# A change to a kernel

A Trainium2 kernel in raw Bass. Each change is traced through the code before it is run; then its result is given, and at the end why.

## The inputs

From the reference program:

~~~python
D_MODEL = 1024
BATCH = 1
SEQ = 512
DEPTH = 1
CONV_CH = D_MODEL // 2
CONV_WIDTH = 31
MLA_HEADS = 8
QK_NOPE = D_MODEL // 16
QK_ROPE = D_MODEL // 32
V_DIM = D_MODEL // 16
Q_LORA = 3 * D_MODEL // 8
KV_LORA = D_MODEL // 4
N_BRANCH = 2
IN_COLS = 2 * CONV_CH + Q_LORA + KV_LORA + QK_ROPE + N_BRANCH * D_MODEL
MEM_LEN = 256
X_HEADS = 4
X_HEAD_DIM = D_MODEL // 8
D_FF = 4 * D_MODEL
Q_BLOCK = 128
ROPE_THETA = 10000.0
EPS = 1e-6
CHUNK = 128
A_WIDTH = D_MODEL
A_GROUPS = 8
A_GROUP_DIM = A_WIDTH // A_GROUPS
N_HEADS = 16
HEAD_DIM = 64
B_WIDTH = N_HEADS * HEAD_DIM
DILATED_PATTERNS = ((128, 1), (512, 4), (2048, 16))
BLOCK = 128
N_BRANCHES = 2
NEG_INF = -1e30
IN_COLS_2 = 3 * A_WIDTH + 4 * B_WIDTH + N_BRANCHES * D_MODEL
_drawn_inputs = setup_inputs
def setup_inputs(seed=0):
    out = dict(first_inputs(seed))
    for name, value in second_inputs(seed + 1).items():
        if name != "x":
            out[name + "_2"] = value
    return out
def setup_inputs(seed=0):
    import zlib
    import numpy as np
    out = dict(_drawn_inputs(seed))
    spreads = {}
    factors = {'norm_mix_g': 6.6,
     'conv_b': 3.83,
     'conv_ln_g': 6.507,
     'conv_ln_b': 7.825,
     'q_norm_g': 8.0,
     'kv_norm_g': 8.0,
     'norm_xattn_g': 8.0,
     'norm_mem_g': 8.0,
     'norm_mlp_g': 8.065,
     'final_norm_g': 2.682,
     'b_s_2': 8.232,
     'g_v_2': 25.124}
    for name, (base, spread) in spreads.items():
        noise = np.random.default_rng([zlib.crc32(name.encode()), seed]).standard_normal(out[name].shape)
        drawn = base * np.exp(spread * noise) if base else spread * noise
        out[name] = __import__('jax').numpy.asarray(drawn.astype(out[name].dtype))
    for name, factor in factors.items():
        out[name] = (out[name] * factor).astype(out[name].dtype)
    return out
~~~

## The kernel

This version passes the check below. Parts that the changes do not touch are left out, as marked.

~~~python
from contextlib import ExitStack
import numpy as np
import concourse.bass as bass
from concourse import mybir
F32 = mybir.dt.float32
F32R = mybir.dt.float32r
I32 = mybir.dt.int32
ALU = mybir.AluOpType
ACT = mybir.ActivationFunctionType
AX_X = mybir.AxisListType.X
P = 128
S = 512
D = 1024
# ... lines 14 to 20 left out
HEADS = 8
# ... lines 22 to 24 left out
FF = 4096
EPS = 1e-6
BIG = 1e30
PAIRS = 8
# ... lines 29 to 40 left out
PHASES = [("latent", 6, 6), ("conv", 8, 8), ("mvalues", 1, 0), ("heads", 28, 28), ("mla_out", 4, 8), ("conv_out", 4, 8),
# ... lines 42 to 44 left out
CHUNK0, JOB0, NCHUNKS, NJOBS = {}, {}, 0, 0
for _name, _c, _j in PHASES:
    CHUNK0[_name], JOB0[_name] = NCHUNKS, NJOBS
# ... lines 48 to 63 left out
SPLITS = [("mix", 8, 0), ("q", 3, 1), ("kv", 2, 1), ("xattn", 8, 0), ("mlp", 8, 0), ("raw", 8, 0),
# ... lines 65 to 69 left out
COUNTS = {n: (c, j) for n, c, j in PHASES}
# ... lines 71 to 74 left out
HEAD_TAPS = (2, 2, 4, 6)
NCONST = 4 + 16
SEL_MADE = 7
# ... lines 78 to 83 stand in the diff
class Idx:
    def __init__(self, static, per=0, i=None):
        self.static, self.per, self.i = static, per, i
    def __add__(self, k):
        return Idx(self.static + k, self.per, self.i)
    def times(self, m, k=0):
        v = self.static * m + k
        return v if self.i is None else v + (self.per * m) * self.i
    def v(self):
        return self.times(1)
    def half(self):
        assert self.per % 2 == 0
        return self.static // 2 if self.i is None else self.static // 2 + (self.per // 2) * self.i
    def slot(self, m):
        assert self.per % m == 0
        return self.static % m
def build(nc, a, out):
    ctx = ExitStack()
    with ctx:
        def sem(name):
            return ctx.enter_context(nc.semaphore(name))
# ... lines 105 to 110 left out
        tr = [bank("tr0"), bank("tr1")]
# ... lines 112 to 160 left out
        wh = sb("wh", [P, 4, 1024], F32R)
        wl = sb("wl", [P, 4, 1024], F32R)
        raw = sb("raw", [P, 2, 1024])
# ... lines 164 to 170 left out
        consts = sb("consts", [P, NCONST])
# ... lines 172 to 189 left out
        bias = sb("bias", [P, S])
# ... lines 191 to 193 left out
        dist = trig
        eps, eps4 = small[:, 0:1], small[:, 1:2]
        std, rstd = small[:, 4:8], small[:, 8:12]
# ... lines 197 to 200 left out
        xnmax, xden, xrden = small[:, 32:40], small[:, 40:48], small[:, 48:56]
# ... lines 202 to 222 left out
        nlog = sb("nlog", [P, S])
# ... lines 224 to 226 left out
        ws, bsb = ya[:, PAIRS - 1, 0:P], ya[:, PAIRS - 1, P:2 * P]
# ... lines 228 to 231 left out
        gate_std, gate_rstd, gate_sq = small[:, 32:36], small[:, 36:40], small[:, 40:48]
# ... lines 233 to 236 left out
        AV_BANKS = ((sc[0], sc[1], sc[2], ob), (lin[0], lin[1], tr[0], tr[1]))
        AV_WORK = ((ta, tb), (te, bias))
# ... lines 239 to 249 stand in the diff
        chunk_entered = sem("chunk_entered")
        lin_ready = sem("lin_ready")
        lin_freed = [sem("lin0_freed"), sem("lin1_freed")]
        pool_made, table_made = sem("pool_made"), sem("table_made")
# ... lines 254 to 256 left out
        trig_arg, trig_made = sem("trig_arg"), sem("trig_made")
        sq_made, sq_summed = sem("sq_made"), sem("sq_summed")
        std_made, rstd_made, diag_made, bc_ready = (sem(n) for n in ("std_made", "rstd_made", "diag_made", "bc_ready"))
# ... lines 260 to 266 stand in the diff
        scores_ready, logits_made, probs_made = sem("scores_ready"), sem("logits_made"), sem("probs_made")
        rden_made, o_high, o_low = sem("rden_made"), sem("o_high"), sem("o_low")
        mean_ready, centred = sem("mean_ready"), sem("centred")
        y_norm, y_tanh, y_made, y_high, y_low = (sem(n) for n in ("y_norm", "y_tanh", "y_made", "y_high", "y_low"))
# ... lines 271 to 278 stand in the diff
        x1_made = sem("x1_made")
        g_square, g_poly, g_tanh = sem("gelu_square"), sem("gelu_poly"), sem("gelu_tanh")
        rbc_made = sem("rbc_made")
# ... lines 282 to 285 left out
        keys_placed = sem("keys_placed")
        qk_high = sem("queries_keys_high")
        h_added = sem("h_added")
# ... lines 289 to 303 stand in the diff
        ob_ready, yb_made, yb_high, yb_low = (sem(n) for n in ("ob_ready", "yb_made", "yb_high", "yb_low"))
        ya_high, ya_low = sem("ya_high"), sem("ya_low")
        fin_copied, fin_normed, stored = sem("fin_copied"), sem("fin_normed"), sem("stored")
# ... lines 307 to 313 left out
        def now(eng, v):
            return v if isinstance(v, int) else eng.snap(eng.to_reg(v))
        def phase(name, per_c=0, per_j=0, i=None):
            return Idx(CHUNK0[name], per_c, i), Idx(JOB0[name], per_j, i)
# ... lines 318 to 321 left out
        def chain(eng, s):
            done = [0]
            def step(ins):
                done[0] += 1
                ins.then_inc(s, 1)
                eng.wait_ge(s, done[0])
# ... lines 328 to 334 left out
        WIDTH = {"q": QLORA, "kv": KVLORA, "conv": CONV}
# ... lines 336 to 354 left out
        def jobs_of(g):
            at = 2 + 7 * g
            return (at, at + 1, at + 2) + ((at + 5, at + 6) if g < PAIRS - 1 else (at + 3, at + 4))
# ... lines 358 to 363 left out
        def _(sp):
            def view(w):
                return w.rearrange("(k p) m -> p k m", p=P)
            def place(c, k, m):
                at = now(sp, (c + -1).v())
# ... lines 369 to 374 stand in the diff
                sp.dma_start(place(c, k, m), src).then_inc(raw_landed[c.slot(2)], 16)
            def load_rope(c, w, first, rope, k):
                half = ROPE // 2
                src, second, front = (view(w)[:, :, bass.ds(now(sp, at), n)] for at, n in
                                      ((first, 96), (rope + half, half), (rope, half)))
                dst = place(c, k, P)
                sp.dma_start(dst[:, :, 0:96], src).then_inc(raw_landed[c.slot(2)], 16)
                sp.dma_start(dst[:, :, 96:96 + half], second).then_inc(swapped_landed, 16)
                sp.dma_start(dst[:, :, 96 + half:P], front).then_inc(swapped_landed, 16)
            def stream(name, w, first, k, m):
                with sp.Fori(0, COUNTS[name][0] // 4) as i:
                    c, _ = phase(name, 4, 0, i)
                    for n in range(4):
                        load(c + n, w, first + m * n + (m * 4) * i, k, m)
# ... lines 389 to 394 left out
            sp.wait_ge(x_landed[QT - 1], 16)
            for m in range(1, 5):
                if m == 2:
                    sp.dma_start(crows[:], a["conv_w"][0]).then_inc(taps_landed, 16)
                    sp.dma_start(consts[:], a["shape_consts"]).then_inc(consts_landed, 16)
# ... lines 400 to 409 left out
            def load_heads(c, heads, first, last):
                dst = place(c, 2, 64 * (heads.stop - heads.start)).rearrange("p k (n e) -> p k n e", e=64)
                for k, landed in ((0, raw_landed[c.slot(2)]), (1, second_landed)):
                    sp.dma_start(dst[:, k, :, :], w_ukv[:, k, heads, first:last]).then_inc(landed, 16)
# ... lines 414 to 426 left out
            for m in range(4):
                if m == 3:
                    sp.wait_ge(y_tanh, CT)
                    sp.dma_start(memtok[:], a["mem"][0].rearrange("(q p) n -> p q n", p=P)).then_inc(mem_landed, 16)
# ... lines 431 to 440 left out
            for half in range(2):
                stream(f"up{half}", a["w_mlp1"][0], half * FF // 2, DT, P)
                with sp.Fori(0, 4) as i:
                    c, _ = phase(f"down{half}", 4, 0, i)
                    for m in range(4):
                        first = half * FF // 2 + (m % 2) * D
# ... lines 447 to 458 left out
            for i in range(PAIRS):
                for m, first in zip(jobs_of(i), (0, 2, 6, 7, 8)):
                    if first == 7:
# ... lines 462 to 464 left out
                        sp.wait_ge(mix_read, i + 1)
                        sp.dma_start(ws, weights).then_inc(gating_landed, 16)
                        sp.dma_start(bsb, biases).then_inc(gating_landed, 16)
# ... lines 468 to 470 left out
            sp.wait_ge(yb_made, PAIRS)
            sp.dma_start(out_gain, a["g_final_2"].partition_broadcast(P)).then_inc(gain_landed, 16)
            c, _ = phase("w_out2")
            for m in range(8):
                n, k = 512 * (m // 4), 2 * (m % 4)
                src = view(a["w_out_2"][0])[:, k:k + 2, n:n + 512]
                sp.dma_start(place(c + m, 2, 512), src).then_inc(raw_landed[(c + m).slot(2)], 16)
            for q in range(QT):
                for n in range(2):
                    sp.wait_ge((fin_scaled_scalar, fin_scaled_vector)[n], q + 1)
                    sp.dma_start(out[0][q * P:(q + 1) * P, 512 * n:512 * n + 512], fin[:, q, 512 * n:512 * n + 512])\
                        .then_inc(stored, 16)
            sp.wait_ge(stored, 16 * 2 * QT)
        @block.gpsimd
        def _(pool):
            step = chain(pool, pool_steps)
# ... lines 487 to 492 left out
            def add_squares(name):
                n = NTOK.get(name, S)
                for f in range(1, NTILES[name]):
                    s_ = SQ0[name] + f
                    pool.wait_ge(sq_made, s_ + 1)
# ... lines 498 to 504 left out
            pool.tensor_tensor(conv_total[:], acc[:, 0, :], acc[:, 1, :], ALU.add).then_inc(conv_added, 1)
            for t in range(2, CT):
                pool.wait_ge(tap_done, (t + 1) * (TAPS + 1))
                pool.wait_ge(conv_added, t - 1)
                pool.tensor_tensor(conv_total[:], conv_total[:], acc[:, t, :], ALU.add).then_inc(conv_added, 1)
# ... lines 510 to 513 left out
            step(pool.iota(dint, [[-1, S]], base=S - P, channel_multiplier=1))
            pool.tensor_copy(dist[:], dint).then_inc(pool_made, 1)
            add_squares("mlp")
            pool.wait_ge(table_made, 1)
            pool.affine_select(out=nlog[:], in_=nlog[:], compare_op=ALU.is_ge, fill=BIG, base=S - P,
# ... lines 519 to 522 left out
            pool.wait_ge(sums_cleared, 2)
            with pool.Fori(0, DT) as f:
                for n, (total, part) in enumerate(((sum_h, ta), (sum_x1, tb))):
# ... lines 526 to 537 stand in the diff
                at = slice(k * w + m * P, k * w + (m + 1) * P)
                ins = pe.matmul(o, wh[:, slot, at], xh_, start=start, stop=False)
                if enter:
                    ins.then_inc(chunk_entered, 1)
                pe.matmul(o, wh[:, slot, at], xl_, start=False, stop=False)
                return pe.matmul(o, wl[:, slot, at], xh_, start=False, stop=stop)
            def open_job(j):
                wait(pe, lin_freed[j.slot(2)], j.half())
                return lin[j.slot(2)]
# ... lines 547 to 552 stand in the diff
                    if k in between:
                        between[k]()
                    ins = products(o, c.slot(4), k, 0, xh_[:, k, :], xl_[:, k, :], k == 0, k == rows - 1, P, k == 0)
                ins.then_inc(lin_ready, 1)
            def two_jobs(c, j, xh_, xl_, before=None, between=None):
                wait(pe, lo_made, (c + 1).v())
                for m in range(2):
                    if m and between is not None:
                        between()
                    o = open_job(j + m)[:]
                    for k in range(4):
                        if before is not None and m == 0:
# ... lines 565 to 578 left out
            def sum_total(name):
                pe.wait_ge(std_made, NORM_NO[name])
                pe.wait_ge(sq_added, ADD0[name] + NTILES[name] - 1)
                if name in PARTS:
                    pe.wait_ge(total_split, SPLIT[name])
                    spread(tr[1], name).then_inc(sq_summed, 1)
# ... lines 585 to 593 left out
            def broadcast(name):
# ... lines 595 to 599 left out
                pe.matmul(tr[0][:, 0:n], ones[:], te[:, 0:n], start=True, stop=True).then_inc(bc_ready, 1)
# ... lines 601 to 655 left out
            for q in range(QT):
                if q == QT - 1:
                    pe.wait_ge(vecs_landed, 16 * len(VECS))
                    pe.transpose(tr[0][:, 0:NVEC], vrows[0:NVEC, :], ident[0:NVEC, 0:NVEC]).then_inc(vec_ready, 1)
                pe.wait_ge(x_landed[q], 16)
                pe.wait_ge(xn_made, q + 1)
# ... lines 662 to 667 left out
            for m in range(6):
# ... lines 669 to 683 left out
                if m == 1:
                    pe.wait_ge(vec_copied, 2)
                    pe.wait_ge(deviations_placed, 1)
                    pe.wait_ge(xt_copied, H_COPIED[6])
                    spread(tr[0], "deviations").then_inc(deviations_spread, 1)
# ... lines 689 to 850 left out
            def token_products(c, m, q, ready):
                bank = AV_BANKS[m // 4][q]
                slot, tok = (c + m).slot(4), slice(q * P, (q + 1) * P)
                for k in range(2):
                    f, at = 2 * (m % 4) + k, slice(512 * k, 512 * k + 512)
                    if ready is values_ready and m < 4 and q == 0:
                        pe.wait_ge(u_low, U0["raw"] + f + 1)
# ... lines 858 to 865 left out
            for m in range(8):
                pe.wait_ge(lo_made, (c + m + 1).v())
# ... lines 868 to 880 left out
            for m in range(6):
                pe.wait_ge(lo_made, (c + m + 1).v())
# ... lines 883 to 886 left out
            for q in range(QT):
                for m in (6, 7):
                    pe.wait_ge(lo_made, (c + m + 1).v())
# ... lines 890 to 903 left out
            def pair(g):
# ... lines 905 to 912 left out
                def turn_mixing():
                    pe.wait_ge(ws_masked, g + 1)
                    wait(pe, logits_made, n1.times(4, 1))
                    pe.transpose(tr[0][:, 0:P], ws, ident[:]).then_inc(wst_ready, 1)
                def mix():
                    pe.wait_ge(atok_placed, g + 1)
# ... lines 919 to 923 left out
                value, gate, late_gate, first, second = jobs_of(g)
# ... lines 925 to 944 left out
            pe.wait_ge(lo_made, (c + 1).v())
            pe.wait_ge(yb_low, PAIRS)
# ... lines 947 to 950 left out
            pe.wait_ge(lo_made, (c + 2).v())
            branch_products(1, range(0, 7), 7)
            pe.wait_ge(yb_low, PAIRS + 1)
# ... lines 954 to 975 left out
            for m in range(6):
                pe.wait_ge(lo_made, (c + m + 1).v())
# ... lines 978 to 982 left out
            for q in range(QT):
                for m in (6, 7):
                    pe.wait_ge(lo_made, (c + m + 1).v())
                    token_rows(m, q)
        @block.scalar
        def _(act):
            for q in range(QT):
                act.dma_start(xtok[:, q, :], a["x"][0][q * P:(q + 1) * P, :]).then_inc(x_landed[q], 16)
            act.dma_start(raw[:, 0, :].rearrange("p (k m) -> p k m", k=DT),
                          a["w_in"][0].rearrange("(k p) m -> p k m", p=P)[:, :, 2 * CONV:2 * CONV + P])\
                .then_inc(raw_landed[0], 16)
            def split(c):
                if c.i is None and c.static >= NCHUNKS:
                    return
                size = chunk_size(c.static)
                v = 16 * (c.static // 2 + 1)
                act.wait_ge(raw_landed[c.slot(2)], v if c.i is None else v + (8 * c.per) * c.i)
                if size == 3 * P or c.static == CHUNK0["latent"] + 5:
                    unit, at = divmod(c.static - CHUNK0["heads"], 7)
                    v = 32 if size != 3 * P else 64 + 32 * (2 * unit + at // 4)
                    act.wait_ge(swapped_landed, v if c.i is None else v + (8 * c.per) * c.i)
                if size == 2 * P:
                    act.wait_ge(second_landed, 32 + 16 * ((c.static - CHUNK0["heads"]) // 7))
                elif c.static == CHUNK0["mvalues"]:
# ... lines 1007 to 1012 stand in the diff
            def to(j, dst, func, rows=slice(0, P), n=S, **kw):
                act.activation(dst, read(j)[rows, 0:n], func, **kw).then_inc(lin_freed[j.slot(2)], 1)
# ... lines 1015 to 1024 left out
            def norm_std(name):
# ... lines 1026 to 1028 left out
                if name in SPREAD:
                    act.activation(SPREAD[name][:], tr[1][:], ACT.Identity if name == "mlp" else ACT.Sqrt, bias=eps,
                                   scale=1.0 / WIDTH.get(name, D)).then_inc(std_made, 1)
                    return
                n = NTOK.get(name, S) // P
                act.activation(std[:, 0:n], tr[1][:, 0:n], ACT.Sqrt, bias=eps,
                               scale=1.0 / WIDTH.get(name, D)).then_inc(std_made, 1)
            def norm_high(name, dst):
                for f in range(SPLIT_TILES[name]):
                    u = U0[name] + f
                    act.wait_ge(u_made, NORMED0[name] + f + 1)
                    act.activation(dst[:, f, :], (tc, td)[u % 2][:], ACT.Copy).then_inc(u_high, 1)
            def gain_high(dst, src, gain):
                act.activation(dst, src, ACT.Identity, scale=gain).then_inc(u_high, 1)
# ... lines 1043 to 1048 left out
            def o_split(f, at):
                wait(act, ob_ready, f.times(1, 1))
                act.activation(oh[:, at, :], ob[:], ACT.Copy).then_inc(o_high, 1)
            act.wait_ge(start_made, 2)
            act.activation(small[:, 2:3], eps, ACT.Sqrt)
            def x_deviation(q):
                act.wait_ge(xsq_made, q + 1)
                act.activation(std[:, q:q + 1], x_sq[:, q:q + 1], ACT.Sqrt, bias=eps, scale=1.0 / D)\
                    .then_inc(x_std if q < QT - 1 else std_made, 1)
# ... lines 1058 to 1062 left out
            def keep_normed(f):
                act.wait_ge(u_low, U0["mix"] + f + 1)
                act.activation(h[:, f, :], XN_BANKS[f][:], ACT.Copy).then_inc(xt_copied, 1)
# ... lines 1066 to 1090 left out
            act.activation(PARTS["kv"][0], TOTAL.get("kv", sq_total)[:, 0:S], ACT.Copy).then_inc(total_split, 1)
# ... lines 1092 to 1103 left out
            def weights(n, p):
# ... lines 1105 to 1107 left out
                act.activation((pa[:, 896:1280], pb[:])[p], sc[2][:, 0:384], ACT.Copy).then_inc(turned_act, 1)
            def probabilities(n):
                exps(Idx(n))
                act.wait_ge(rden_made, n + 1)
                for q in range(QT):
                    at = logit[:, LOFF[q]:LOFF[q] + KEYS[q]]
                    act.activation(at, at, ACT.Copy, scale=rden[:, q:q + 1]).then_inc(probs_scaled, 1)
# ... lines 1115 to 1124 left out
            for u in range(HEADS // 2):
# ... lines 1126 to 1128 left out
                act.activation(kt[0:64, :], read(j + 1)[0:64, :], ACT.Copy).then_inc(keys_placed, 1)
                act.activation(td[0:64, :], read(j + 1)[64:128, :], ACT.Copy).then_inc(lin_freed[(j + 1).slot(2)], 1)
# ... lines 1131 to 1153 left out
            for t in range(CT + 1):
                if t < CT:
# ... lines 1156 to 1158 left out
                    act.activation((ta, tb)[t % 2][:], y, ACT.Tanh, bias=hb[:, t:t + 1], scale=0.5).then_inc(y_tanh, 1)
# ... lines 1160 to 1200 left out
            def x_exps(hd):
                for q in range(QT):
# ... lines 1203 to 1205 left out
                    act.activation(xp[:, hd % 2, q, :], b[:, (q % 2) * MEM:(q % 2 + 1) * MEM], ACT.Exp,
                                   bias=xnmax[:, k:k + 1], scale=minus_rstd[:, q:q + 1], accum_out=xden[:, k:k + 1]).then_inc(xp_made, 1)
# ... lines 1208 to 1257 left out
            for half in range(2):
                with act.Fori(1 - half, 4) as i:
                    up(half, i)
                with act.Fori(0, 4) as i:
                    c, _ = phase(f"down{half}", 4, 2, i)
                    for m in range(2):
                        split(c + (2 * m + 2))
                        split(c + (2 * m + 3))
                        if half == 1:
                            f = Idx(m, 2, i)
                            grown, added = now(act, f.times(1, DT + 1)), now(act, f.times(2, 1))
# ... lines 1269 to 1283 left out
            def av_take(n, q):
                k = 4 * n + q
                act.wait_ge(av_ready, k + 1)
                act.activation(av_slot(n, q), AV_BANKS[n][q][:].rearrange("p (g d) -> p g d", g=4), ACT.Copy,
                               scale=rstd[:, q:q + 1]).then_inc(av_taken, 1)
# ... lines 1289 to 1302 left out
            def normed_high(*tiles):
                for f in tiles:
                    act.wait_ge(u_made, NORMED0["second"] + f + 1)
                    act.activation(vh[:, f, :], (tc, td)[(U0["second"] + f) % 2][:], ACT.Copy).then_inc(u_high, 1)
            def value_take(n, q):
                act.wait_ge(values_ready, 4 * n + q + 1)
                act.activation(gb[:, 4 * n:4 * n + 4, q * P:(q + 1) * P],
                               AV_BANKS[n][q][:].rearrange("p (g d) -> p g d", g=4), ACT.Copy,
                               scale=rstd[:, q:q + 1]).then_inc(values_taken, 1)
# ... lines 1312 to 1317 left out
            act.activation(std[:], final_sq[:], ACT.Sqrt, bias=eps).then_inc(std_made, 1)
# ... lines 1319 to 1353 left out
            act.wait_ge(gate_total, 1)
            act.activation(gate_std, gate_sq[:, 0:QT], ACT.Sqrt, bias=eps4, scale=1.0 / D).then_inc(gate_std_made, 1)
            c, j = phase("pairs")
            def queries_and_keys(g):
                at = query_job(g)
                act.activation(qh[:], read(j + at)[:], ACT.Copy, scale=DILATED_Q_SCALE).then_inc(qk_high, 1)
                split(c + (at + 3))
                act.activation(kh[:], read(j + (at + 1))[:], ACT.Copy).then_inc(qk_high, 1)
                split(c + (at + 4))
            queries_and_keys(0)
            for i in range(PAIRS):
                g, n0, n1 = Idx(i), Idx(HEADS + 2 * i), Idx(HEADS + 2 * i + 1)
                value, gate, late_gate, first, second = jobs_of(i)
# ... lines 1367 to 1371 left out
                act.activation(ta[:], read(j + gate)[:], ACT.Tanh, scale=0.5).then_inc(silu_tanh, 1)
                split(c + (gate + 3))
                evacuated(act, j + gate)
                act.activation(ta[:], read(j + late_gate)[:], ACT.Tanh, scale=0.5).then_inc(silu_tanh, 1)
# ... lines 1376 to 1378 left out
                act.activation(wst[:], tr[0][:, 0:P], ACT.Copy).then_inc(wst_placed, 1)
                if i < PAIRS - 1:
                    queries_and_keys(i + 1)
                act.wait_ge(atok_placed, i + 1)
# ... lines 1383 to 1388 left out
                act.activation(ybh[:, i, :], tc[:], ACT.Copy).then_inc(yb_high, 1)
# ... lines 1390 to 1394 left out
            for m in range(DT):
# ... lines 1396 to 1398 left out
                act.activation(vh[:, m, :], ya[:, m, :], ACT.Copy).then_inc(ya_high, 1)
            c, _ = phase("proj_a")
            act.wait_ge(ya_low, DT)
            for m in range(DT):
                split(c + (m + 2))
                act.wait_ge(m_made, DT + m + 1)
                act.activation(uh[:, m, :], (tc, td)[m % 2][:], ACT.Copy).then_inc(m_high, 1)
# ... lines 1406 to 1422 left out
            for q in range(QT):
                row_squares(1, q)
                act.wait_ge(row_squared, QT + q + 1)
                act.activation(std[:, q:q + 1], row_sq[:, QT + q:QT + q + 1], ACT.Sqrt, bias=row_sq[:, q:q + 1],
                               scale=1.0 / D).then_inc(row_std, 1)
                act.wait_ge(row_gained, q + 1)
                act.wait_ge(row_rstd, q + 1)
                act.activation(fin[:, q, 0:512], fin[:, q, 0:512], ACT.Copy, scale=rstd[:, q:q + 1])\
                    .then_inc(fin_scaled_scalar, 1)
        @block.vector
        def _(dve):
            step = chain(dve, vector_steps)
# ... lines 1435 to 1444 stand in the diff
            def freed(ins, j):
                ins.then_inc(lin_freed[j.slot(2)], 1)
            def low(dst, whole, high, high_sem, k, low_sem):
                dve.wait_ge(high_sem, k)
                dve.tensor_tensor(dst, whole, high.bitcast(F32), ALU.subtract).then_inc(low_sem, 1)
            def norm_rstd(name, dst=rstd):
                k, n = NORM_NO[name], NTOK.get(name, S) // P
                dve.wait_ge(std_made, k + 1)
                dve.reciprocal(dst[:, 0:n], std[:, 0:n]).then_inc(rstd_made, 1)
# ... lines 1454 to 1469 left out
            def split_total(name, total):
                high, low_ = PARTS[name]
                step(dve.tensor_copy(high, total))
                dve.tensor_tensor(low_, total, high.bitcast(F32), ALU.subtract).then_inc(total_split, 1)
            def norm_spread(name):
                k, rows = NORM_NO[name], SPREAD[name]
                dve.wait_ge(std_made, k + 1)
                dve.reciprocal(rows[:], rows[:]).then_inc(rstd_made, 1)
# ... lines 1478 to 1492 left out
            def gain_low(dst, src, gain, high, k):
                dve.wait_ge(u_high, k)
                dve.scalar_tensor_tensor(dst, src, gain, high.bitcast(F32), ALU.mult, ALU.subtract).then_inc(u_low, 1)
            def maxima(n, ready=scores_ready, banks=SECOND, scored=None):
                for q in range(QT):
# ... lines 1498 to 1501 left out
                    dve.tensor_tensor_reduce(logit[:, LOFF[q]:LOFF[q] + KEYS[q]], banks[q][:, o:o + KEYS[q]],
                                             bias[:, S - KEYS[q]:S], 1.0, 3e38, ALU.add, ALU.min,
                                             nmax[:, q:q + 1]).then_inc(logits_made, 1)
            for k, s_ in enumerate((logits_made, mix_read, yb_low, ya_made,
                                    hsq_added)):
                dve.memset(small[:, 64 + k:65 + k], 0.0).then_inc(s_, 1)
# ... lines 1508 to 1515 left out
            for o in (64, 96):
                dve.tensor_tensor(sel[64:128, o:o + 32], ident[64:128, 64:96], ident[64:128, 96:128], ALU.add)\
                    .then_inc(start_made, 1)
# ... lines 1519 to 1526 stand in the diff
                    dve.wait_ge(rstd_made, 1)
                dve.wait_ge(x_landed[q], 16)
                dve.tensor_scalar(xn[:, q, :], xtok[:, q, :], rstd[:, q:q + 1], None, ALU.mult).then_inc(xn_made, 1)
# ... lines 1530 to 1534 left out
            dve.tensor_copy(cols[:], tr[0][:, 0:NVEC]).then_inc(vec_copied, 1)
# ... lines 1536 to 1544 left out
            def rope_arguments():
# ... lines 1546 to 1556 left out
                step(dve.scalar_tensor_tensor(tmp, ang, -1.0, ang, ALU.mult, ALU.max))
                step(dve.tensor_scalar(tmp, tmp, c_b, c_c, ALU.mult, ALU.add))
                dve.scalar_tensor_tensor(ang, ang, c_a, tmp, ALU.mult, ALU.add).then_inc(trig_arg, 1)
            c, j = phase("latent")
            for m in range(6):
# ... lines 1562 to 1564 left out
                if m == 0:
                    dve.wait_ge(vec_ready, 2)
                    dve.tensor_copy(taps[:].rearrange("p (t w) -> p t w", t=CT),
                                    tr[1][:, 0:CT * 32].rearrange("p (t w) -> p t w", t=CT)[:, :, 0:TAPS])\
                        .then_inc(vec_copied, 1)
                    diagonal_parts("deviations", std, deviations_placed)
                if m == 2:
# ... lines 1572 to 1578 stand in the diff
            dve.tensor_tensor(PARTS["kv"][1], TOTAL.get("kv", sq_total)[:, 0:S], PARTS["kv"][0].bitcast(F32), ALU.subtract)\
                .then_inc(total_split, 1)
            for m in range(3):
# ... lines 1582 to 1585 left out
            def tap(t, w):
                zt, at = z[:, t, w:w + S], (acc[:, t, :], te[:])[w % 2]
                tap_ = taps[:, TAPS * t + w:TAPS * t + w + 1]
                if w == 0:
                    return dve.tensor_scalar(at, zt, tap_, col("conv_b", t), ALU.mult, ALU.add)
                if w == 1:
                    return dve.tensor_scalar(at, zt, tap_, None, ALU.mult)
                return dve.scalar_tensor_tensor(at, zt, tap_, at, ALU.mult, ALU.add)
# ... lines 1594 to 1609 left out
            for m in range(1, 8):
# ... lines 1611 to 1615 left out
                if m % 2:
# ... lines 1617 to 1621 left out
                    dve.scalar_tensor_tensor(zt, th, 1.0, zt, ALU.add, ALU.mult).then_inc(z_made, 1)
# ... lines 1623 to 1629 left out
            def head(n, j, chunks):
# ... lines 1631 to 1636 left out
                dve.reciprocal(rden, den).then_inc(rden_made, 1)
# ... lines 1638 to 1698 left out
            def merge(f, j, mine, other, base):
# ... lines 1700 to 1702 left out
                dve.tensor_tensor((tc, td)[f % 2][:], mine[:, f, :], other[:, f, :], ALU.add).then_inc(m_made, 1)
# ... lines 1704 to 1714 left out
            for m in range(4):
# ... lines 1716 to 1718 left out
                if m == 2:
                    dve.wait_ge(std_made, NORM_NO["mem"] + 1)
                    dve.reciprocal(mem_rstd, std[:, 0:2]).then_inc(rstd_made, 1)
            merge_low(DT - 1, 0)
            c, j = phase("w_out")
            for m, (kind, n) in enumerate(W_ORDER):
# ... lines 1725 to 1729 left out
                for f in MEM_TURNS.get(m, {}).values():
                    dve.wait_ge(mem_high, f + 1)
                    dve.scalar_tensor_tensor(meml[:, f, :], sc[f % 3][:, 0:MEM], col("norm_mem_g", f),
                                             memh[:, f, :].bitcast(F32), ALU.mult, ALU.subtract).then_inc(mem_low, 1)
                if kind == "w":
                    add_to_h(n, j + m, 0.5)
                else:
                    dve.wait_ge(xk_high, n + 1)
                    freed(dve.tensor_tensor(xkl[:, n, :], read(j + m)[:, 0:MEM], xk[:, n, :].bitcast(F32), ALU.subtract),
                          j + m)
            def x_maxima(hd):
# ... lines 1741 to 1757 stand in the diff
            def x_copied(hd):
                for b in range(2):
                    dve.wait_ge(xpt_act, 2 * hd + b + 1)
                    at = slice(256 * b, 256 * b + 256)
                    dve.tensor_tensor(X_TURNED_LOW[hd][:, :, at], tr[b][:].rearrange("p (k q) -> p k q", k=2),
                                      X_TURNED[hd][:, :, at].bitcast(F32), ALU.subtract).then_inc(xpt_dve, 1)
            def x_query_low(hd):
                dve.wait_ge(xq_high, hd + 1)
                j = phase("xq")[1] + hd
                freed(dve.scalar_tensor_tensor(xql[:, hd, :], read(j)[:], CROSS_Q_SCALE, xq[:, hd, :].bitcast(F32),
                                               ALU.mult, ALU.subtract), j)
# ... lines 1769 to 1772 left out
            for m in range(XH):
                lower(c + (m + 2))
                if m == 1:
                    norm_rstd("xattn")
                    dve.tensor_scalar(minus_rstd, rstd, -1.0, None, ALU.mult).then_inc(minus_made, 1)
# ... lines 1778 to 1789 left out
            for q in range(2):
                dve.wait_ge(xv_high, q + 1)
                dve.tensor_tensor(xvl[:, q, :], lin[q][:], xv[:, q, :].bitcast(F32), ALU.subtract).then_inc(xv_placed, 1)
# ... lines 1793 to 1825 left out
            for half in range(2):
# ... lines 1827 to 1830 left out
                with dve.Fori(0, 4) as i:
                    c, j = phase(f"down{half}", 4, 2, i)
                    for m in range(2):
# ... lines 1834 to 1839 left out
                        dve.tensor_tensor(at, part[:], at, ALU.add).then_inc(h_added, 1)
                        if half == 1:
                            dve.wait_ge(u_high, f.times(1, U0["raw"] + 1))
# ... lines 1843 to 1845 left out
                if half == 0:
# ... lines 1847 to 1860 left out
                    dve.tensor_tensor(nlog[:], rbc[:], bias[:], ALU.add).then_inc(table_made, 1)
# ... lines 1862 to 1870 left out
            dve.tensor_tensor(rstd, rstd, final_rstd, ALU.mult).then_inc(token_rstd, 1)
# ... lines 1872 to 1875 left out
            dve.tensor_copy(rbc[:], tr[0][:]).then_inc(rbc_made, 1)
            dve.wait_ge(rbc_made, 1)
            def bend(j, k):
                dve.wait_ge(g_square, k)
                dve.scalar_tensor_tensor(tb[:], ta[:], 1.0 / GELU_A, read(j)[:], ALU.add, ALU.mult).then_inc(g_poly, 1)
# ... lines 1881 to 1892 left out
            def av_poly_(n, q):
# ... lines 1894 to 1897 left out
                dve.scalar_tensor_tensor(poly[:].rearrange("p (g d) -> p g d", g=4),
                                         square[:].rearrange("p (g d) -> p g d", g=4), 1.0 / GELU_A,
                                         av[:, 4 * n:4 * n + 4, q * P:(q + 1) * P], ALU.add, ALU.mult).then_inc(av_poly, 1)
# ... lines 1901 to 1939 left out
                av_gelu(1, q)
                if q > 1:
                    lower(c + (q + 7))
# ... lines 1943 to 1956 stand in the diff
                dve.wait_ge(rden_made, n.times(1, 1))
                for q in range(QT):
                    p = logit[:, LOFF[q]:LOFF[q] + KEYS[q]]
                    dve.tensor_scalar(p, p, rden[:, q:q + 1], None, ALU.mult).then_inc(probs_scaled, 1)
            def turn_blocks(n, p, *parts):
# ... lines 1962 to 1967 left out
                if 3 in parts:
                    ins.then_inc(blocks_turned, 1)
                    dve.wait_ge(blocks_turned, (n + (1 - HEADS)).v())
            c, j = phase("pairs")
# ... lines 1972 to 1982 left out
            def weighed(i, late_gate):
                dve.wait_ge(ob_ready, HEADS // 2 + 1 + i)
# ... lines 1985 to 1989 left out
            for i in range(PAIRS):
                g, n0, n1 = Idx(i), Idx(HEADS + 2 * i), Idx(HEADS + 2 * i + 1)
                value, gate, late_gate, first, second = jobs_of(i)
# ... lines 1993 to 2008 left out
                dve.tensor_tensor(atok[:], av[:, i, :].rearrange("p (q d) -> p q d", q=QT),
                                  gate_rstd.unsqueeze(2).broadcast_to([P, QT, P]), ALU.mult).then_inc(atok_placed, 1)
# ... lines 2011 to 2029 left out
                dve.scalar_tensor_tensor(ta[:].rearrange("p (q t) -> p q t", q=QT),
                                         tr[1][:].rearrange("p (q t) -> p q t", q=QT),
                                         cols[:, bass.ds(COL["g_v_2"] + i, 1)], bsb.unsqueeze(1).broadcast_to([P, QT, P]),
                                         ALU.mult, ALU.add).then_inc(mix_read, 1)
# ... lines 2034 to 2067 left out
            def add_rows(n, q):
# ... lines 2069 to 2072 left out
                dve.scalar_tensor_tensor(at, bank[:], 0.5, at, ALU.mult, ALU.add).then_inc(rows_added, 1)
# ... lines 2074 to 2088 left out
            for q in range(QT):
                add_rows(1, q)
                dve.wait_ge(row_std, q + 1)
                dve.reciprocal(rstd[:, q:q + 1], std[:, q:q + 1]).then_inc(row_rstd, 1)
# ... lines 2093 to 2122 left out
~~~

## The check

Each version is built for the chip and then run in the instruction-level simulator with its race detector on. The run must end, and the outputs must be finite and agree with the reference within bounds. A version can fail by a data race, a semaphore race, a deadlock, NaN or inf, wrong values, a read of memory that it has not written, or a refusal by the build. The simulator fills memory that was never written with NaN and refuses most reads of bytes that still belong to an earlier tile.

## Change 1, to the kernel above

~~~diff
--- before.py
+++ after.py
@@ -78,6 +78,9 @@
 ROUND = 1.5 * 2.0 ** 23
 TWO_PI = (6.28125, 0.00193500518798828125, 2 * np.pi - 6.28125 - 0.00193500518798828125)
 TWO_PI = tuple(float(v) for v in TWO_PI)
+def added_chunk(c):
+    k = c.static - CHUNK0["pairs"]
+    return k if c.i is None and 0 <= k < COUNTS["pairs"][0] and k % 2 else None
 def chunk_size(c):
     k = c - CHUNK0["heads"]
     return 1024 if not 0 <= k < COUNTS["heads"][0] else (3 * P, 2 * P, 1024, 1024, 3 * P, 1024, 1024)[k % 7]
@@ -239,11 +242,12 @@
         mem_landed, vecs_landed, taps_landed, consts_landed = (
             sem(n + "_landed") for n in ("mem", "vecs", "taps", "consts"))
         total_split = sem("total_split")
+        minus_high_made = sem("minus_high_made")
+        low_added = [sem("low0_added"), sem("low1_added")]
         x_landed = [sem(f"x{q}_landed") for q in range(QT)]
         xsq_made = sem("xsq_made")
-        deviations_placed, deviations_spread, h_restored = (
-            sem(n) for n in ("deviations_placed", "deviations_spread", "h_restored"))
-        x_std, x_rstd, xn_made = sem("x_std"), sem("x_rstd"), sem("xn_made")
+        deviations_placed, deviations_spread = sem("deviations_placed"), sem("deviations_spread")
+        x_std, xn_made = sem("x_std"), sem("xn_made")
         raw_landed = [sem("raw0_landed"), sem("raw1_landed")]
         swapped_landed, gating_landed = sem("swapped_landed"), sem("gating_landed")
         hi_made, lo_made = sem("hi_made"), sem("lo_made")
@@ -260,7 +264,6 @@
         u_made, u_high, u_low = sem("u_made"), sem("u_high"), sem("u_low")
         kr_ready, kr_placed = sem("kr_ready"), sem("kr_placed")
         z_made, tap_done = sem("z_made"), sem("tap_done")
-        bias_made = sem("bias_made")
         second_scores_ready = sem("second_scores_ready")
         probs_scaled, turned_ready = sem("probs_scaled"), sem("turned_ready")
         turned_act, blocks_turned = sem("turned_copied_scalar"), sem("blocks_turned")
@@ -271,8 +274,8 @@
         m_made, m_high, m_low = sem("merged_made"), sem("merged_high"), sem("merged_low")
         mt_ready = sem("mt_ready")
         xv_ready, xv_placed = sem("xv_ready"), sem("xv_placed")
-        xs_ready, xmax_made, xp_made, xrden_made, xp_scaled = (
-            sem(n) for n in ("xs_ready", "xmax_made", "xp_made", "xrden_made", "xp_scaled"))
+        xs_ready, xmax_made, xp_made, xp_scaled = (
+            sem(n) for n in ("xs_ready", "xmax_made", "xp_made", "xp_scaled"))
         xpt_ready, xpt_act, xpt_dve = sem("xpt_ready"), sem("xpt_copied_scalar"), sem("xpt_copied_vector")
         xo_ready, xo_high, xo_low = sem("xo_ready"), sem("xo_high"), sem("xo_low")
         f_sq, f_high, f_low = sem("f_sq"), sem("f_high"), sem("f_low")
@@ -289,15 +292,15 @@
         memsq_made, mem_scaled = sem("memsq_made"), sem("mem_rows_scaled")
         sums_cleared, minus_made = sem("sums_cleared"), sem("minus_made")
         hsq_made, hsq_added = sem("hsq_made"), sem("hsq_added")
-        xmin_made, mem_high, mem_low = sem("xmin_made"), sem("mem_high"), sem("mem_low")
+        mem_high, mem_low = sem("mem_high"), sem("mem_low")
         fin_scaled_vector, fin_scaled_scalar = sem("fin_scaled_vector"), sem("fin_scaled_scalar")
         sq_added, conv_added = sem("sq_added"), sem("conv_added")
         added_summed = sem("added_summed")
         av_ready, av_taken, av_square, av_poly, av_tanh, av_made, av_summed = (
             sem(n) for n in ("av_ready", "av_taken", "av_square", "av_poly", "av_tanh", "av_made", "av_summed"))
         token_rstd = sem("token_rstd")
-        gate_total, gate_std_made, gate_rstd_made, atok_placed = (
-            sem(n) for n in ("gate_total", "gate_std_made", "gate_rstd_made", "atok_placed"))
+        gate_total, gate_std_made, atok_placed = (
+            sem(n) for n in ("gate_total", "gate_std_made", "atok_placed"))
         ws_masked, wst_ready, wst_placed = sem("ws_masked"), sem("wst_ready"), sem("wst_placed")
         mix_ready, mix_read, ya_made = sem("mix_ready"), sem("mix_read"), sem("ya_made")
         silu_tanh, gate_prod = sem("silu_tanh"), sem("gate_prod")
@@ -369,6 +372,9 @@
                 if not isinstance(at, int):
                     sp.wait_ge(lo_made, 1)
                 wait(sp, lo_made, at)
+                added = added_chunk(c + -2)
+                if added is not None:
+                    sp.wait_ge(low_added[added // 2 % 2], 16 * (added // 4 + 1))
                 return raw[:, c.slot(2), 0:k * m].rearrange("p (k m) -> p k m", k=k)
             def load(c, w, first, k, m):
                 src = view(w)[:, :, bass.ds(now(sp, first), m)]
@@ -526,12 +532,23 @@
                     pool.wait_ge(hsq_made, 2 * f + (n + 1))
                     pool.wait_ge(hsq_added, 2 * f + n + 1)
                     pool.tensor_tensor(total[:], total[:], part[:], ALU.add).then_inc(hsq_added, 1)
-            with pool.Fori(0, PAIRS) as i:
-                at = now(pool, 32 * i + 32)
-                pool.wait_ge(table_made, 1)
-                pool.wait_ge(gating_landed, at)
+            def add_raw(k):
+                c = CHUNK0["pairs"] + k
+                pool.wait_ge(minus_high_made, k // 2 + 1)
+                pool.dma_start(wl[:, c % 4, :], raw[:, c % 2, :], accum_op=ALU.add).then_inc(low_added[k // 2 % 2], 16)
+            pool.wait_ge(table_made, 1)
+            done = 1
+            for i in range(PAIRS):
+                first = jobs_of(i)[3]
+                while done < first:
+                    add_raw(done)
+                    done += 2
+                pool.wait_ge(gating_landed, 32 * i + 32)
                 pool.affine_select(out=ws, in_=ws, compare_op=ALU.is_ge, fill=0.0, base=0, pattern=[[-1, P]],
                                    channel_multiplier=1).then_inc(ws_masked, 1)
+            while done < COUNTS["pairs"][0]:
+                add_raw(done)
+                done += 2
         @block.tensor
         def _(pe):
             def products(o, slot, k, m, xh_, xl_, start, stop, w, enter):
@@ -547,6 +564,9 @@
             def job(c, j, rows, xh_, xl_, n=S, before=None, between={}):
                 o = open_job(j)[:, 0:n]
                 wait(pe, lo_made, (c + 1).v())
+                added = added_chunk(c)
+                if added is not None:
+                    pe.wait_ge(low_added[added // 2 % 2], 16 * (added // 4 + 1))
                 for k in range(rows):
                     if before is not None:
                         before(k)
@@ -1007,6 +1027,9 @@
                     act.wait_ge(second_landed, 16)
                 wait(act, chunk_entered, (c + -2).v())
                 act.activation(wh[:, c.slot(4), 0:size], raw[:, c.slot(2), 0:size], ACT.Copy).then_inc(hi_made, 1)
+                if added_chunk(c) is not None:
+                    act.activation(wl[:, c.slot(4), :], raw[:, c.slot(2), :], ACT.Copy, scale=-1.0)\
+                        .then_inc(minus_high_made, 1)
             def read(j):
                 act.wait_ge(lin_ready, (j + 1).v())
                 return lin[j.slot(2)]
@@ -1435,10 +1458,13 @@
             def lower(c):
                 if c.i is None and c.static >= NCHUNKS:
                     return
+                if added_chunk(c) is not None:
+                    return
                 size = chunk_size(c.static)
                 dve.wait_ge(hi_made, (c + 1).v())
                 dve.tensor_tensor(wl[:, c.slot(4), 0:size], raw[:, c.slot(2), 0:size],
-                                  wh[:, c.slot(4), 0:size].bitcast(F32), ALU.subtract).then_inc(lo_made, 1)
+                                  wh[:, c.slot(4), 0:size].bitcast(F32), ALU.subtract)\
+                    .then_inc(lo_made, 2 if added_chunk(c + 1) is not None else 1)
             def read(j):
                 dve.wait_ge(lin_ready, (j + 1).v())
                 return lin[j.slot(2)]
@@ -1519,8 +1545,7 @@
             def x_normed(q):
                 if q < QT - 1:
                     dve.wait_ge(x_std, q + 1)
-                    dve.reciprocal(rstd[:, q:q + 1], std[:, q:q + 1]).then_inc(x_rstd, 1)
-                    dve.wait_ge(x_rstd, q + 1)
+                    step(dve.reciprocal(rstd[:, q:q + 1], std[:, q:q + 1]))
                 else:
                     dve.wait_ge(std_made, 1)
                     dve.reciprocal(rstd[:, q:q + 1], std[:, q:q + 1]).then_inc(rstd_made, 1)
@@ -1572,7 +1597,7 @@
                     dve.wait_ge(deviations_spread, 1)
                     dve.wait_ge(xt_copied, DT)
                     for f in range(DT):
-                        dve.tensor_tensor(h[:, f, :], h[:, f, :], tr[0][:], ALU.mult).then_inc(h_restored, 1)
+                        dve.tensor_tensor(h[:, f, :], h[:, f, :], tr[0][:], ALU.mult)
                 if m == 3:
                     norm_spread("q")
             dve.wait_ge(total_split, 1)
@@ -1741,17 +1766,14 @@
                 for b in range(2):
                     dve.wait_ge(xs_ready, 2 * hd + b + 1)
                     s_, k = X_BANKS[hd % 2][b], 4 * (hd % 2) + 2 * b
-                    dve.tensor_reduce(xnmax[:, k:k + 2], s_[:].rearrange("p (q k) -> p q k", q=2), AX_X, ALU.min)\
-                        .then_inc(xmin_made, 1)
-                    dve.wait_ge(xmin_made, 2 * hd + b + 1)
+                    step(dve.tensor_reduce(xnmax[:, k:k + 2], s_[:].rearrange("p (q k) -> p q k", q=2), AX_X, ALU.min))
                     dve.tensor_tensor(xnmax[:, k:k + 2], xnmax[:, k:k + 2], rstd[:, 2 * b:2 * b + 2], ALU.mult)\
                         .then_inc(xmax_made, 1)
             def x_scale(hd):
                 for b in range(2):
                     k = 4 * (hd % 2) + 2 * b
                     dve.wait_ge(xp_made, 4 * hd + 2 * b + 2)
-                    dve.reciprocal(xrden[:, k:k + 2], xden[:, k:k + 2]).then_inc(xrden_made, 1)
-                    dve.wait_ge(xrden_made, 2 * hd + b + 1)
+                    step(dve.reciprocal(xrden[:, k:k + 2], xden[:, k:k + 2]))
                     p_ = xp[:, hd % 2, 2 * b:2 * b + 2, :]
                     dve.tensor_tensor(p_, p_, xrden[:, k:k + 2].unsqueeze(2).broadcast_to([P, 2, MEM]), ALU.mult)\
                         .then_inc(xp_scaled, 1)
@@ -1943,14 +1965,11 @@
             dve.wait_ge(av_summed, 2 * QT)
             dve.tensor_tensor(gate_sq[:, 0:QT], gate_sq[:, 0:QT], gate_sq[:, QT:2 * QT], ALU.add).then_inc(gate_total, 1)
             dve.wait_ge(gate_std_made, 1)
-            dve.reciprocal(gate_rstd, gate_std).then_inc(gate_rstd_made, 1)
-            dve.wait_ge(gate_rstd_made, 1)
+            step(dve.reciprocal(gate_rstd, gate_std))
             dve.wait_ge(pool_made, 4)
             def mask(n, k):
                 dve.wait_ge(logits_made, n.times(4, 1))
-                dve.scalar_tensor_tensor(bias[:], dist[:], consts[:, bass.ds(4 + k, 1)], nlog[:], ALU.mult, ALU.add)\
-                    .then_inc(bias_made, 1)
-                dve.wait_ge(bias_made, (n + (1 - HEADS)).v())
+                step(dve.scalar_tensor_tensor(bias[:], dist[:], consts[:, bass.ds(4 + k, 1)], nlog[:], ALU.mult, ALU.add))
             def scale_probs(n):
                 wait(dve, probs_made, n.times(4, 4))
                 dve.reciprocal(rden, den).then_inc(rden_made, 1)
~~~

### Trace

1. Diff in order.
- `added_chunk` names the odd chunks of phase "pairs", but only when `c.i is None`.
- New semaphores are `minus_high_made` and `low_added[0..1]`. Removed are `h_restored`, `x_rstd`, `bias_made`, `xrden_made`, `xmin_made` and `gate_rstd_made`.
- SP `place` gains a `low_added` wait for chunk c-2.
- The Pool `Fori` becomes a Python loop with `add_raw`, an accumulating DMA from `raw[c%2]` into `wl[c%4]`.
- PE `job` gains a `low_added` wait.
- ACT `split` also writes `wl` with scale -1.
- DVE `lower` skips odd pairs chunks and adds 2 to `lo_made` on the even ones.
- Five DVE increment-and-wait pairs become `step`, and the `h` restore loses its increment.

2. Count of chunks. `jobs_of(0)` = (2,3,4,7,8). `jobs_of(7)` has at = 51 and gives (51,52,53,54,55). The pairs jobs are 0..55, and with one 1024-wide chunk each the phase has 56 chunks, the last of them odd. Let C be `CHUNK0["pairs"]`. C's own parity does not matter, since the buffers use absolute c on both sides.

3. Does `lo_made` keep its total? `lower(C+0)` adds 2, giving C+2; `lower(C+1)` returns at once. `lower(C+54)` moves it from C+54 to C+56, and `lower(C+55)` returns. Chunk C-1 has an even successor and adds 1. The totals agree. The meaning changes: `lo_made >= C+56` now holds before chunk C+55 has been split at all. Every user of that value needs the second wait.

4. PE on k=1: `lo_made >= C+2`, then `low_added[0] >= 16`. On k=3 it is `low_added[1] >= 16`, on k=5 `low_added[0] >= 32`, on k=55 (55//2=27, sem 1, 55//4+1=14) 224. Sem 1 carries k=3,7,...,55, 14 DMAs, 224. The values match. `wh` of an odd chunk is covered as well: `minus_high_made` comes from the ACT instruction after the one that writes `wh`, and the Trainium skill gives ScalarE a strict FIFO.

5. Can two DMAs share one `low_added` semaphore in flight, the hazard the Trainium skill's DMA page describes? k=5 needs `minus_high_made >= 3`. Its split waits for `chunk_entered` at C+3, so k=2 has entered, and PE runs job k=1 with its wait before that. k=1's 16 have therefore arrived. A middle case, k=29 after k=25, has k=26 entered first. No overlap.

6. The ACT write of `wl[c%4]`: chunk c-4 used it last. `chunk_entered >= c-2` means c-3's first matmul completed, and PE matmuls complete in order, so the readers of c-4 are done. Closed by `wait(act, chunk_entered, (c + -2).v())`.

7. The operand rules. The accumulate reads fp32 `raw` and writes float32r `wl`. That is a cast and an accumulate, both of which the Trainium skill allots to SWDGE, and the issuer is `pool.dma_start`. Whether both may sit in one DMA on float32r the skill does not say. The value is raw - high, since rounding a negated number gives the negated rounding. `minus_high_made` orders the read-modify-write after the seed.

8. Does Pool's in-order queue deadlock? For i=0 `first` is 7, so k=1,3,5 are added, then gating 32 is awaited. SP issues that gating load at job 7, after placing chunk 6. For i=1: k=7,9,11,13, then gating 64. Chunk 13 is placed before job 14, and its split is `split(c + (gate + 3))` with gate=10, ahead of the ACT copy of `wst`. For i=7 `first` is 54: up to 53, then gating 256, then 55. No addition waits for a mask issued behind it in the printed order. The body of `pair` is left out, so the PE position of `turn_mixing` is not confirmed.

9. The `step` replacements. `x_maxima`, `x_scale` and `mask` use Python integers for `hd` and static `Idx` in the pairs loop, so `done[0]` advances once per executed instruction. Each dependent read still follows a wait. The `h` restore has no printed waiter, and later DVE increments come behind it in FIFO order.

10. SP within pairs. Chunk k=3 overwrites the raw slot of k=1: `lo_made >= C+2` alone would be early, but `added_chunk(c + -2)` = 1 supplies `low_added[0] >= 16`, which implies that ACT has read the slot and the DMA has too. The same holds for k=55 over k=53.

11. SP after pairs. Chunk C+57 overwrites `raw` slot (C+57)%2, that of k=55. Its ordinary wait is `lo_made >= C+56`, met by `lower(C+54)`. The only protection left is the `low_added[1] >= 224` wait. `added_chunk(c + -2)` returns 55 only if `c.i is None`. But `stream` builds `c, _ = phase(name, 4, 0, i)` under `sp.Fori`, and `load(c + n, ...)` hands `place` a symbolic index. With n=1, static is C+57, so static-2 is in pairs, yet `c.i` is not None and the result is None: no wait is emitted.

12. Is the phase after pairs streamed? The SP lines 468 to 470 are left out. Those three lines must hold the load of each pairs chunk and the loads of the projections that precede "w_out2"; the printed form able to do an eight-chunk phase in one line is `stream`. This is not shown directly.

13. If streamed, follow i=0. Chunk C+56 waits for `lo_made >= C+55` and passes once `lower(C+54)` has made C+56. Chunk C+57 waits for C+56 and passes on the same increment. Nothing then orders its DMA write with the landing of k=55, with ACT's two reads of that slot, or with the Pool accumulate's read. Both loads would also be counting on the same `raw_landed`. ACT cannot split k=55 before `chunk_entered` reaches C+53, so an overlap is real, not merely formal.

14. The entry edge. DVE's printed `lower(c + (q + 7))` ahead of pairs is static, so no symbolic index is seen crossing into k=0 or 1 there. k=0 and 1 have c-2 outside pairs and need only `lo_made`.

15. Weighing. Within pairs the protocol closes. At the exit the combined increment declares chunk 55 lowered early, and the replacement wait vanishes for a symbolic index. The forecast is a data race on `raw` between the load of chunk C+57 and the readers of chunk C+55. The unseen SP lines and the float32r accumulate are the remaining uncertainty.

Verdict before the run: it fails with a data race (chance of passing: 32 in 100).

### Result

The version failed with a data race.

~~~text
RaceCondition: Single-core race (core 0)
WRITE(raw) without proper synchronization with prior op READ(raw) which is Activation instruction #806, but this WRITE is only synchronized with Activation instructions through #803. The current op is SDMA packets on HWDGE queue of SP (qSPDynamicHW) engines 0,1,2,3,4,5,6,7,8,9,10,11,12,13,14,15 (#267 on engine 0).
Prior Instruction I-8784 : ACT Activation out=[dt.float32r@wl_set+2048:[[4096, 128], [1, 1024]]] in=[dt.float32@raw_set:[[2048, 128], [1, 1024]], 0, -1, 0] func=ActivationFunctionType.Copy  update:S[minus_high_made]++1
Current Instruction I-784 :  SP DMACopy out=[dt.float32@raw_set:[[2048, 128], [128, 8], [1, 128]], R64[SP_bcreg0_lo:SP_bcreg0_hi]] in=[dt.float32@in_w_proj_b_2_dram_set:R[SP_tmp_782][[1024, 128], [131072, 8], [1, 128]], R64[SP_bcreg0_lo:SP_bcreg0_hi]] queue=qSPDynamicHW mode=Copy oob_is_err=True cce_op=AluOpType.bypass single_packet=False ant_dge_precooked=True  update:S[raw0_landed]+=16
~~~

## Trying a fix

Steps 11 to 13 found this: the unguarded WRITE is the `w_proj_b_2` load, I-784, which updates `raw0_landed`; the unordered READ is Activation #806, I-8784, updating `minus_high_made`. `place` must supply the 224 wait on `low_added[1]` for a loop index, judging `static` alone.

~~~diff
--- before.py
+++ after.py
@@ -373,5 +373,5 @@
                     sp.wait_ge(lo_made, 1)
                 wait(sp, lo_made, at)
-                added = added_chunk(c + -2)
+                added = added_chunk(Idx((c + -2).static))
                 if added is not None:
                     sp.wait_ge(low_added[added // 2 % 2], 16 * (added // 4 + 1))
~~~

The first pass now waits for `low_added[1] >= 224`, so the load follows both reads of chunk 55's slot; later passes find the count already met. Other loop positions have static-2 on an even pairs chunk or outside pairs. Chunk 55's addition needs gating count 256, whose load SP issues earlier, so no cycle appears. Wrong values from the accumulate, or a fault past this point, could still show, but passing is likely. Chance of passing: 84 in 100.

The patched version passed the check.

The pass confirms that the loop-indexed load lacked the `low_added` wait; the patched version was not run on a chip. The patch cures the fault: it orders the load behind ACT's two reads of chunk 55's slot and behind the read by that chunk's addition, while every odd-chunk accumulate stays. Dropping `c.i is None and` inside `added_chunk` is another place to mend, untried. That the loop directly follows "pairs" rests on left-out lines.

## Why change 1 failed

The rule is the code's: a slot is refilled only after its last reader. Before the change, `lower(C+55)` supplied the last count of `wait(sp, lo_made, at)`, after `hi_made` and its own read of the slot; the counter then meant what the load needed.

A chip could be harmed: its engines synchronise only through semaphores, so the new weights could replace data still unread.

The trace in hindsight. The forecast was right. Step 11 decided it, with step 3 supplying the early count and step 13 the order of events. Step 12 rested on left-out lines. Its "must hold the load of each pairs chunk" is a guess, since the printed `zip` covers five of the seven jobs of each pair but the last, and other left-out lines could hold the rest. The message's register offset supports a loop-indexed projection load. Step 8 left the place of `turn_mixing` open and step 7 the float32r accumulate. The patched version keeps both, so the check accepts them; the chip is not settled by that.

To carry over. When one increment covers two ring-buffer chunks and a second wait replaces the lost order, check every wait on that counter, the first loads after the phase included, especially where the helper that decides on the second wait returns nothing for a loop-indexed chunk.
